# A change to a kernel

A Trainium2 kernel in raw Bass. Each change is traced through the code before it is run; then its result is given, and at the end why.

## The inputs

From the reference program:

~~~python
D_MODEL = 1024
BATCH = 1
SEQ = 1024
DEPTH = 1
D_HEAD = 64
N_HEADS_TOTAL = D_MODEL // D_HEAD
D_MIX = N_HEADS_TOTAL * D_HEAD
N_HEADS_DSA = N_HEADS_TOTAL // 2
N_HEADS_FOX = N_HEADS_TOTAL - N_HEADS_DSA
N_IDX_HEADS = 4
D_IDX = 64
TOP_K_MAX = 256
ROPE_THETA = 500000.0
ROT_DIM = D_HEAD // 4
ROT_DIM_IDX = D_IDX // 4
D_FF = ((8 * D_MODEL // 3 + 255) // 256) * 256
BLOCK_Q_FOX = 128
BLOCK_Q_DSA = 64
N_MOD = 6
RMS_EPS = 1e-6
SPLIT_SIZES = (
    N_HEADS_DSA * D_HEAD,
    N_HEADS_DSA * D_HEAD,
    N_HEADS_DSA * D_HEAD,
    N_IDX_HEADS * D_IDX,
    D_IDX,
    N_IDX_HEADS,
    N_HEADS_FOX * D_HEAD,
    N_HEADS_FOX * D_HEAD,
    N_HEADS_FOX * D_HEAD,
    N_HEADS_FOX,
)
D_IN = int(sum(SPLIT_SIZES))
SPLIT_POINTS = [int(v) for v in np.cumsum(SPLIT_SIZES)[:-1]]
kernel_name = "hymba_dsa_fox_adaln_block"
_drawn_inputs = setup_inputs
def setup_inputs(seed: int = 0) -> dict:
    key = jax.random.key(seed)
    ks = jax.random.split(key, 16)
    f32 = jnp.float32
    nrm = lambda k, shape, s: jax.random.normal(k, shape, f32) * s
    x = jax.random.normal(ks[0], (BATCH, SEQ, D_MODEL), f32)
    c = jax.random.normal(ks[1], (BATCH, D_MODEL), f32)
    offset = jax.random.randint(ks[2], (BATCH, 1), 0, 1024, dtype=jnp.int32)
    positions = (offset + jnp.arange(SEQ, dtype=jnp.int32)[None, :]).astype(jnp.int32)
    return {
        "x": x,
        "c": c,
        "positions": positions,
        "ada_w": nrm(ks[3], (DEPTH, D_MODEL, N_MOD * D_MODEL), 0.5 * D_MODEL ** -0.5),
        "ada_b": nrm(ks[4], (DEPTH, N_MOD * D_MODEL), 0.02),
        "norm_attn_g": 1.0 + nrm(ks[5], (DEPTH, D_MODEL), 0.02),
        "w_in": nrm(ks[6], (DEPTH, D_MODEL, D_IN), D_MODEL ** -0.5),
        "b_forget": 2.0 + nrm(ks[7], (DEPTH, N_HEADS_FOX), 0.5),
        "dsa_norm_g": 1.0 + nrm(ks[8], (DEPTH, N_HEADS_DSA * D_HEAD), 0.02),
        "fox_norm_g": 1.0 + nrm(ks[9], (DEPTH, N_HEADS_FOX * D_HEAD), 0.02),
        "w_out": nrm(ks[10], (DEPTH, D_MIX, D_MODEL), D_MIX ** -0.5),
        "norm_ffn_g": 1.0 + nrm(ks[11], (DEPTH, D_MODEL), 0.02),
        "w_gate": nrm(ks[12], (DEPTH, D_MODEL, D_FF), D_MODEL ** -0.5),
        "w_up": nrm(ks[13], (DEPTH, D_MODEL, D_FF), D_MODEL ** -0.5),
        "w_down": nrm(ks[14], (DEPTH, D_FF, D_MODEL), D_FF ** -0.5),
        "final_norm_g": 1.0 + nrm(ks[15], (D_MODEL,), 0.02),
    }
def setup_inputs(seed=0):
    import zlib
    import numpy as np
    out = dict(_drawn_inputs(seed))
    spreads = {}
    factors = {'norm_attn_g': 4.594,
     'dsa_norm_g': 8.0,
     'fox_norm_g': 8.0,
     'norm_ffn_g': 8.0,
     'final_norm_g': 2.867}
    for name, (base, spread) in spreads.items():
        noise = np.random.default_rng([zlib.crc32(name.encode()), seed]).standard_normal(out[name].shape)
        drawn = base * np.exp(spread * noise) if base else spread * noise
        out[name] = __import__('jax').numpy.asarray(drawn.astype(out[name].dtype))
    for name, factor in factors.items():
        out[name] = (out[name] * factor).astype(out[name].dtype)
    return out
~~~

## The kernel

This version passes the check below. Parts that the changes do not touch are left out, as marked.

~~~python
from contextlib import ExitStack
import numpy as np
import concourse.bass as bass
from concourse import mybir
F32 = mybir.dt.float32
F32R = mybir.dt.float32r
I32 = mybir.dt.int32
ALU = mybir.AluOpType
ACT = mybir.ActivationFunctionType
P = 128
SEQ = 1024
D = 1024
TT = SEQ // P
KT = D // P
DH = 64
NH = 8
IH = 4
ROT = DH // 4
HALF = ROT // 2
# ... lines 20 to 25 left out
BANK = 512
GW = NH * DH
# ... lines 28 to 40 left out
CHUNK_COL = [COL_IDX, COL_FOX, COL_FOX + GW, COL_FOX + 2 * GW, 0, GW, 2 * GW]
NC = len(CHUNK_COL)
PIECES = 4
N_PROJ = NC * PIECES
N_OUT = KT
FIRST_TOPK = TOPK // P
UNITS = 2 * NH * TT
# ... lines 48 to 50 left out
    order = [("front",), ("angles",)] + [("tile", 0, t) for t in range(TT // 2 + 2, TT)]
# ... lines 52 to 55 left out
    step, at = 0, first_score + COUNT_TILE
# ... lines 57 to 64 left out
    for ch in range(1, NC):
# ... lines 66 to 84 left out
MOD_AT = [(hd, t) for hd, tiles in MOD_TILES.items() for t in tiles]
MOD_SLOT = [n % 2 if n < 4 else (n + 2) % 4 if n < 28 else 2 + n % 2 for n in range(4 * KT)]
# ... lines 87 to 101 stand in the diff
QK_BASE = {1: 0, 2: 1, 4: 2, 5: 3}
ANGLE_UNITS = [TT + 5, TT + 6, 2 * TT + 5, 2 * TT + 6]
ROPE_HEADS = (4, 5, 6)
REPS = P // HALF
PAIRS = FT // 2
# ... lines 107 to 112 left out
def products():
    order = []
# ... lines 115 to 126 left out
N_SLOT = 7
# ... lines 128 to 131 left out
DOWN = ["5", "1", "3", "2", "4", "7", "6"]
# ... lines 133 to 141 left out
DOWN_SUMS = [m for m in range(N_DOWN) if RIGHT[DOWN[m // PAIRS]][1]]
GA_BASE = 4 * [16] + 2 * [8 * (N_PROJ - PIECES)]
GB_BASE = 4 * [32] + 2 * [8 * KT]
# ... lines 145 to 151 stand in the diff
    return slice(0, BANK) if t < TT // 2 else slice(BANK, D)
DOWN_BY_V = [m for m in DOWN_SUMS if m % PAIRS % 3 == 1]
SEM_USED = 1
COPIED_OUT = {0: (2, 2), 1: (9, 1), 3: (13, 1)}
LATE_DOWN = 4
def halves(n):
# ... lines 158 to 172 stand in the diff
    ada_w, ada_b, w_in, w_out = ada_w[0], ada_b[0], w_in[0], w_out[0]
    w_gate, w_up, w_down = w_gate[0], w_up[0], w_down[0]
    qk_dram = nc.dram_tensor("qk_scratch", (len(TURNED), GW, SEQ), F32, kind="Internal").ap()
    v_dram = nc.dram_tensor("v_scratch", (len(VALUES), SEQ, GW), F32, kind="Internal").ap()
    cum_dram = nc.dram_tensor("cum_scratch", (2, NH, SEQ), F32, kind="Internal").ap()
    x1_dram = nc.dram_tensor("x1_scratch", (SEQ, D), F32, kind="Internal").ap()
    g2_dram = nc.dram_tensor("g2_scratch", (1, D), F32, kind="Internal").ap()
# ... lines 180 to 185 stand in the diff
        def alloc(stack, name, shape, dt=F32):
            return stack.enter_context(nc.sbuf_tensor(name, shape, dt))
        def at(kb, name, shape, dt=F32):
            with ExitStack() as s:
                if kb:
                    alloc(s, f"below_{name}", [P, int(kb * 256)])
                return alloc(s, name, shape, dt)
        ident = alloc(ctx, "ident", [P, P])
# ... lines 194 to 237 left out
        kbi = at(200, "kbi", [P, SEQ], F32R)
        marks_c = at(160, "marks_c", [P, 2, SEQ])
# ... lines 240 to 253 stand in the diff
        CQ = at(104, "CQ", [P, 2, SEQ], F32R)
        CK = at(112, "CK", [P, 2, SEQ], F32R)
        strip = at(120, "strip", [P, SEQ])
        junk = at(124, "junk", [P, BANK])
        nmin = at(126, "nmin", [P, UNITS])
# ... lines 259 to 273 stand in the diff
        XL = [at(kb, f"XL{i}", [P, KT // 2, BANK], F32R) for i, kb in enumerate((188, 148, 172))]
# ... lines 275 to 290 left out
        fgr = at(192, "fgr", [P, D])
        sq2 = at(196, "sq2", [P, D])
# ... lines 293 to 298 stand in the diff
        vec_in = sem("vec_in")
# ... lines 300 to 312 left out
        qkv_in = [sem(f"qkv_in{i}") for i in range(2)]
        ckb_in = [sem(f"ckb_in{i}") for i in range(2)]
        mod_bias_in = sem("mod_bias_in")
# ... lines 316 to 337 left out
        w_ready = sem("w_ready")
# ... lines 339 to 365 left out
        qk_hi = sem("qk_hi")
        k_lo = sem("k_lo")
        q_lo = sem("q_lo")
        strip_ok = sem("strip_ok")
        cq_ready = vec_ok
        md_ms = sem("md_ms")
        md_done = sem("md_done")
        qk_pe = sem("qk_pe")
        lg_done = sem("lg_done")
        ex_done = sem("ex_done")
        tp_pe = sem("tp_pe")
# ... lines 377 to 382 stand in the diff
        md_ev = sem("md_ev")
# ... lines 384 to 401 left out
        g2_out = sem("g2_out")
# ... lines 403 to 441 left out
        count = [0, 0]
# ... lines 443 to 450 left out
        def _(sp):
            def load_piece(n):
# ... lines 453 to 459 left out
                src = w_in[2 * j * P:(2 * j + 2) * P, :].rearrange("(a p) n -> p a n", p=P)
# ... lines 461 to 468 left out
            def load_vec(row, vec):
                rows = vec.shape[0] // P
# ... lines 471 to 488 left out
            sp.dma_start(posi[:], positions.rearrange("(t p) -> t p", p=P)).then_inc(pos_in, 16)
# ... lines 490 to 508 stand in the diff
            def rope_rows(i):
                rows = qk_dram[2:4].rearrange("c (h d) s -> (c h) d s", d=DH)
                return rows[:, i * HALF:(i + 1) * HALF, :]
            def load_cum(hd):
                if hd >= 2:
                    sp.wait_ge(qk_pe, TT * (hd - 1))
                sp.dma_start(CK[DH:DH + 2, hd % 2, :].bitcast(F32), cum_dram[:, hd, :]).then_inc(ckb_in[hd % 2], 16)
                sp.dma_start(CQ[DH + 2:DH + 4, hd % 2, :].bitcast(F32), cum_dram[:, hd, :]).then_inc(ckb_in[hd % 2], 16)
            for ch in range(1, NC):
                if ch == 5:
                    for i in range(2):
# ... lines 520 to 534 stand in the diff
                    if ch in TURNED:
                        f, half = divmod(t, 2)
                        dst = qk_dram[QK_BASE[ch], f * P:(f + 1) * P, half * BANK:(half + 1) * BANK]
                    else:
                        dst = v_dram[VALUES.index(ch), t * P:(t + 1) * P, :]
# ... lines 540 to 545 stand in the diff
            def load_mod(n):
                i, k = divmod(n, KT)
                if MOD_PREV[n] is not None:
                    sp.wait_ge(md_done, MOD_PREV[n] + 1)
                elif n == 0:
                    sp.wait_ge(tk_done, TT - FIRST_TOPK)
                elif MOD_SLOT[n] == 2:
# ... lines 553 to 570 stand in the diff
                    sp.wait_ge(qk_pe, TT)
# ... lines 572 to 583 left out
                if hd in (12, 13):
# ... lines 585 to 613 stand in the diff
                sp.dma_start(O[:, t, :], x[t * P:(t + 1) * P, :]).then_inc(x_tile[t], 16)
            sp.wait_ge(g2_out, 16)
            load_ff(0, 1, 1)
            for t in range(TT):
                sp.wait_ge(x1_ok, 2 * t + 2)
                sp.dma_start(x1_dram[t * P:(t + 1) * P, :], O[:, t, :]).then_inc(x_tile[t], 16)
            sp.wait_ge(h2_pe, 2 * TT)
            load_ff(0, 1, 0)
            def load_down(m):
# ... lines 623 to 635 left out
                for e, part in enumerate(RIGHT[form][0:2]):
                    if part:
                        row, col = (2 * j + part[0]) * P, part[1] * BANK
# ... lines 639 to 680 left out
        def _(pool):
# ... lines 682 to 697 left out
            def split(n, hi, lo, src, inc=1, rounded=False):
                if not rounded:
                    pool.tensor_copy(hi, src).then_inc(w_hi, inc)
                pool.wait_ge(w_hi, n + 1)
                return pool.tensor_tensor(lo, src, hi.bitcast(F32), ALU.subtract)
            for n in range(N_PROJ):
# ... lines 704 to 715 left out
                held = raw0[:, n, 0:2 * w] if ch == 0 else raw[:, n % 2, 0:2 * w]
# ... lines 717 to 719 left out
            pool.memset(CQ[DH:DH + 4].bitcast(F32), 1.0).then_inc(strip_ok, 1)
            pool.wait_ge(strip_ok, 1)
            pool.memset(CK[DH:DH + 4].bitcast(F32), -1.0).then_inc(strip_ok, 1)
            pool.wait_ge(strip_ok, 2)
            pool.memset(strip[:, 0:SEQ - P], 0.0).then_inc(strip_ok, 1)
            pool.tensor_copy(strip[:, SEQ - P:], causal[:]).then_inc(strip_ok, 1)
            def prepare(hd):
                b, i = hd % 2, 0 if hd == 0 else 2 - hd % 2
# ... lines 728 to 745 stand in the diff
                    pool.wait_ge(rope_d, 2)
                    for i in range(2):
                        pool.tensor_tensor(RX[i][:], RX[i][:], cos[:], ALU.mult).then_inc(rope_d, 1)
                else:
                    pool.wait_ge(rope_d, 4)
# ... lines 751 to 769 stand in the diff
            prepare(1)
            for i, angle in enumerate((cosT, sinT)):
                pool.tensor_copy(spread[i][:], angle[:].unsqueeze(2).to_broadcast([P, TT, REPS, HALF])).then_inc(spread_ok, 1)
# ... lines 773 to 786 stand in the diff
            def arrived(i, mat, form):
# ... lines 788 to 844 left out
        def _(act):
# ... lines 846 to 962 left out
            def evac_group(g):
                n = group_no[g]
                act.wait_ge(tp_pe, n + 1)
                src = PS[:, 4 + n % 2, :]
                if g[0] == "C":
                    i, half = divmod(g[1], 2)
                    if g[1] == 0:
                        for e in range(2):
                            act.wait_ge(stage_out[e], 16 * (NC - 1) * TT // 2)
                        act.wait_ge(marks_free, 1)
                    act.copy(turnF[i][:, half * BANK:(half + 1) * BANK], src).then_inc(tp_ev, 1)
# ... lines 974 to 989 stand in the diff
                act.activation(LP[:, u % 3, 0:n], LP[:, u % 3, 0:n], ACT.Exp, bias=nmin[:, u:u + 1], scale=-1.0,
                               accum_out=sums[:, u:u + 1]).then_inc(ex_done, 1)
            def roots(kind):
# ... lines 993 to 999 stand in the diff
                if s in MOD_UNITS:
# ... lines 1001 to 1015 stand in the diff
            def root2(t):
# ... lines 1017 to 1019 left out
                act.activation(xn2[:, t % 2, :], O[:, t, :], ACT.Square, accum_out=stat[:, 0, t:t + 1]).then_inc(h2_sq, 1)
                act.wait_ge(h2_sq, t + 1)
                act.activation(stat[:, 1, t:t + 1], stat[:, 0, t:t + 1], ACT.Sqrt, bias=epsc[:],
                               scale=1.0 / D).then_inc(h2_root, 1)
# ... lines 1024 to 1174 left out
        def _(dve):
# ... lines 1176 to 1318 left out
            def count(t, op, limit):
                if n_tk >= 2:
                    dve.wait_ge(tk_st, n_tk - 1)
                did(dve.tensor_scalar(marks[0][:, n_tk % 2, 0:P * (t + 1)], view(t), limit, 0.0, op, ALU.add,
                                      accum_out=col(0, t)))
# ... lines 1324 to 1421 left out
            choice = choose()
# ... lines 1423 to 1429 stand in the diff
            for t in range(FIRST_TOPK, TT):
# ... lines 1431 to 1433 left out
            dve.tensor_tensor(fg[:, 3, :], fg[:, 2, :], fg[:, 1, :], ALU.subtract).then_inc(fg_v, 1)
# ... lines 1435 to 1451 left out
            def biased(u):
# ... lines 1453 to 1464 left out
                dve.wait_ge(qk_pe, u + 1)
                b = 2 * (u % 2)
# ... lines 1467 to 1490 stand in the diff
                v = O[:, t, col:col + width]
# ... lines 1492 to 1500 left out
            LATE = 2 * DH
            dve.wait_ge(pj_pe, NC * TT)
# ... lines 1503 to 1511 stand in the diff
                if hd == 14:
# ... lines 1513 to 1515 left out
                if hd == 13 and t == 5:
                    dve.wait_ge(yroot, 1)
                    dve.reciprocal(rstd[:, 1, TT:2 * TT], stat[:, 3, TT:2 * TT]).then_inc(yrstd, 1)
# ... lines 1519 to 1521 left out
                advance(CHOICE_LATE.get(s, 0))
            def y_low(g):
# ... lines 1524 to 1540 stand in the diff
            for g in range(KT // 2, KT // 2 + 2):
                y_low(g)
            dve.wait_ge(yroot, 2)
            dve.reciprocal(rstd[:, 1, 0:TT], stat[:, 3, 0:TT]).then_inc(yrstd, 1)
# ... lines 1545 to 1554 left out
            def halves_of(t):
                half, tt = divmod(t, TT // 2)
                rows, cols = slice(t * P, (t + 1) * P), slice(tt * P, (tt + 1) * P)
# ... lines 1558 to 1773 left out
        def _(pe):
# ... lines 1775 to 1855 left out
            def index_scores(t, half):
                n = P * (t + 1)
                for h in range(half * IH // 2, (half + 1) * IH // 2):
# ... lines 1859 to 1865 left out
                    for b, w in halves(n):
                        dst = PS[:, 4 + 2 * (si % 2) + b // BANK, 0:w]
# ... lines 1868 to 1878 left out
            for step in PROJ_ORDER:
# ... lines 1880 to 1889 left out
                elif step[0] == "angles":
                    pe.wait_ge(pos_row, 1)
                    pe.wait_ge(nt_act, 2 * KT)
                    pe.wait_ge(nt_hi_a, KT)
# ... lines 1894 to 1907 stand in the diff
                        last = pe.matmul(dst[:, j % 4:j % 4 + 1], mod23[:, j // KT, (j % KT) * P:(j % KT + 1) * P], ones[:, 0:1],
                                         start=True, stop=True)
                    last.then_inc(tp_pe, 1)
                    return
                if g[0] == "C":
                    i, half = divmod(g[1], 2)
                    pe.wait_ge(spread_ok, SPREAD_OK + i + 1)
                    srcs = [spread[i][:, 4 * half + e, :, :].rearrange("p a d -> p (a d)") for e in range(4)]
                else:
                    u, b = g[1], g[2]
                    pe.wait_ge(ex_done, u + 1)
                    first, w = halves(P * (u % TT + 1))[b]
                    srcs = [LP[:, u % 3, first + i * P:first + (i + 1) * P] for i in range(w // P)]
                for i, src in enumerate(srcs):
                    last = pe.transpose(dst[:, i * P:(i + 1) * P], src, ident[:])
                last.then_inc(tp_pe, 1)
            def logits(u):
# ... lines 1925 to 1937 left out
                for b, w in halves(P * (t + 1)):
                    dst = PS[:, 2 * (u % 2) + b // BANK, 0:w]
                    pe.matmul(dst, q, KA[i][:, b:b + w], start=True, stop=False)
                    if hd < NH:
                        last = pe.matmul(dst, CQ[0:DH + 4, hd % 2, t * P:(t + 1) * P], CK[0:DH + 4, hd % 2, b:b + w],
                                         start=False, stop=True)
# ... lines 1944 to 1965 stand in the diff
                    turn(("C", ANGLE_UNITS.index(s)))
                if s in MOD_UNITS:
                    turn(("M", MOD_GROUP[MOD_UNITS.index(s)]))
# ... lines 1969 to 1983 stand in the diff
                    if q == 2 * TT - 1 and k in WO_LAST:
# ... lines 1985 to 1987 left out
            for g, (k, half) in enumerate(Y_GROUPS):
# ... lines 1989 to 1992 left out
                if g == KT + KT // 2:
                    for q in range(2, 4):
# ... lines 1995 to 2001 stand in the diff
                    last = pe.transpose(PS[:, 4 + g % 4, i * P:(i + 1) * P], O[:, 4 * half + i, k * P:(k + 1) * P], ident[:])
# ... lines 2003 to 2113 left out
def kernel(**inputs):
# ... lines 2115 to 2120 left out
    for name in _INS:
        a = _np.ascontiguousarray(inputs[name])
        arrays[f"in_{name}_dram"] = a
        args.append(nc.dram_tensor(f"in_{name}_dram", a.shape, _mybir.dt.from_np(a.dtype), kind="ExternalInput").ap())
    args.append(nc.dram_tensor("out_dram", (1, SEQ, D), _mybir.dt.float32, kind="ExternalOutput").ap())
# ... lines 2126 to 2128 left out
~~~

## The check

Each version is built for the chip and then run in the instruction-level simulator with its race detector on. The run must end, and the outputs must be finite and agree with the reference within bounds. A version can fail by a data race, a semaphore race, a deadlock, NaN or inf, wrong values, a read of memory that it has not written, or a refusal by the build. The simulator fills memory that was never written with NaN and refuses most reads of bytes that still belong to an earlier tile. The race detector takes semaphore waits and drains, with what follows from them, as order. Queue order serves between TensorE's matmuls and transposes, except in the row-tile case below; on another engine it does not order a compute instruction's write after an earlier compute instruction's read, whatever the distance. It also counts as data races, when nothing orders them, two engines on one PSUM bank and 32-partition quadrant, reads included; two matmuls from different row tiles of one tiling mode into one bank and quadrant; and two Pool instructions in which different Q7 cores both read or both write the same 16 partitions, the cores being counted from each operand's start partition. A wait on an engine's compute instruction covers its earlier compute instructions. Most reads of SBUF or PSUM bytes last written under another tensor's name are refused, padding included.

## Change 1, to the kernel above

~~~diff
--- before.py
+++ after.py
@@ -87,15 +87,24 @@
 MOD_PREV = [max((m for m in range(n) if MOD_SLOT[m] == MOD_SLOT[n]), default=None) for n in range(4 * KT)]
 MOD_USES = [MOD_SLOT[:n + 1].count(MOD_SLOT[n]) for n in range(4 * KT)]
 MOD_BASE = (0, 0, 2, 2)
-V_PARTS = 4
-V_HEADS = {5: 2, 9: 3}
-WO_HEAD = [12, 12, 13, 13, 13, 14, 14, 14]
+V_PARTS = 2
+PAIR = 2 * TT
+N_PAIR = NH
+N_GROUP = TT // 2
+VALUE_AT = {PAIR * p + at: (p, g) for p in range(N_PAIR) for g, at in enumerate((12, 14, 16, 18))}
+EVAC_AT = {PAIR * p + at: (p, half) for p in range(N_PAIR) for half, at in enumerate((15, 19))}
+BACK_AT = {PAIR * p + at: (p, half) for p in range(N_PAIR) for half, at in enumerate((16, 20))}
+NORM_AT = {PAIR * p + at: (p, half) for p in range(N_PAIR) for half, at in enumerate((17, 21))}
+LAST_STEP = PAIR * (N_PAIR - 1) + 21
+LAST_BACK = ("O", N_PAIR - 1, 1)
+WO_ORDER = [0, 1, 4, 5, 6, 7, 3, 2]
+WO_HEAD = {0: 12, 1: 12, 4: 13, 5: 13, 6: 14, 7: 14}
 WO_LAST = (0, 1)
 Y_GROUPS = [(k, half) for ks in (range(KT // 2, KT), range(KT // 2)) for half in range(2) for k in ks]
 CHOICE_OPS = 8
 CHOICE_EARLY = 5 * CHOICE_OPS
-MOD_UNITS = [12 * TT + 4, 12 * TT + 5, 13 * TT + 4, 13 * TT + 5, 14 * TT + 3, 14 * TT + 4, 14 * TT + 5, 14 * TT + 6]
-MOD_GROUP = (0, 1, 4, 5, 6, 7, 2, 3)
+MOD_UNITS = [9 * TT + 3, 9 * TT + 4, 12 * TT + 4, 12 * TT + 5, 13 * TT + 4, 13 * TT + 5, 14 * TT + 5, 14 * TT + 6]
+MOD_GROUP = (4, 5, 0, 1, 6, 7, 2, 3)
 MOD_NEEDS = {0: 8, 1: 8, 2: 32, 3: 32, 4: 16, 5: 16, 6: 24, 7: 24}
 TURNED = (1, 2, 4, 5)
 VALUES = (3, 6)
@@ -145,7 +154,7 @@
 GB_TARGET = []
 for _m in range(N_DOWN):
     GB_TARGET.append((GB_TARGET[_m - DOWN_RAW_B] if _m >= DOWN_RAW_B else GB_BASE[_m]) + (32 if _m in DOWN_SUMS else 16))
-GU_BASE = dict(zip(DOWN, 2 * [8 * (NC - 1) * TT] + [16 * MOD_SLOT.count(0), 16 * MOD_SLOT.count(1)] + 2 * [32 * V_PARTS] + [16]))
+GU_BASE = dict(zip(DOWN, 2 * [8 * (NC - 1) * TT] + [16 * MOD_SLOT.count(0), 16 * MOD_SLOT.count(1)] + 2 * [64 * V_PARTS] + [16]))
 def done_first(t):
     return slice(BANK, D) if t < TT // 2 else slice(0, BANK)
 def done_last(t):
@@ -158,15 +167,19 @@
     return [(b, min(BANK, n - b)) for b in range(0, n, BANK)]
 def transposes_plan():
     order = []
-    for s in range(UNITS + 2):
-        hd, t = divmod(s, TT)
+    for s in range(LAST_STEP):
         if s in ANGLE_UNITS:
             order.append(("C", ANGLE_UNITS.index(s)))
         if s in MOD_UNITS:
             order.append(("M", MOD_GROUP[MOD_UNITS.index(s)]))
-        if s >= 2:
+        if 2 <= s < UNITS + 2:
             order += [("T", s - 2, b) for b in range(len(halves(P * ((s - 2) % TT + 1))))]
+        if s in BACK_AT:
+            order.append(("O", *BACK_AT[s]))
     return order
+def pair_cols(p):
+    first = GW + p * 2 * DH if p < N_PAIR // 2 else (p - N_PAIR // 2) * 2 * DH
+    return slice(first, first + 2 * DH)
 def build(nc, x, c, positions, ada_w, ada_b, norm_attn_g, w_in, b_forget, dsa_norm_g, fox_norm_g,
           w_out, norm_ffn_g, w_gate, w_up, w_down, final_norm_g, out):
     x, c, positions, out = x[0], c[0], positions[0], out[0]
@@ -180,6 +193,11 @@
     gu_dram = nc.dram_tensor("gu_scratch", (len(DOWN), PAIRS, P, BANK), F32, kind="Internal").ap()
     plan = transposes_plan()
     group_no = {g: n for n, g in enumerate(plan)}
+    ev_count = {g: sum(e[0] != "O" for e in plan[:n + 1]) for n, g in enumerate(plan)}
+    back_count = {g: sum(e[0] == "O" for e in plan[:n + 1]) for n, g in enumerate(plan)}
+    n_ev = sum(e[0] != "O" for e in plan)
+    def turn_bank(g):
+        return 6 if g == LAST_BACK else 4 + group_no[g] % 2
     with ExitStack() as ctx:
         def sem(name):
             return ctx.enter_context(nc.semaphore(name))
@@ -240,14 +258,15 @@
         rot = at(196, "rot", [P, 4, TT * (IH + 1) * HALF])
         O = at(0, "O", [P, TT, D])
         g1b = at(32, "g1b", [P, D])
-        g2b = at(36, "g2b", [P, D])
         QT = [at(kb, f"QT{i}", [P, SEQ], F32R) for i, kb in enumerate((180, 40, 52))]
         KA = [at(kb, f"KA{i}", [P, SEQ], F32R) for i, kb in enumerate((184, 44, 56))]
         KB = [at(kb, f"KB{i}", [P, SEQ], F32R) for i, kb in enumerate((188, 48, 60))]
         LP = at(64, "LP", [P, 3, SEQ])
-        PT = at(76, "PT", [P, 2, SEQ])
+        pt_a = [at(203, "PTa0", [P, 2 * P]), at(36, "PTa1", [P, 7 * P]), at(92, "PTa2", [P, 8 * P]), at(76, "PTa3", [P, 15 * P])]
+        pt_a_rest = {0: (1, at(39.5, "PTa0r", [P, P])), 2: (4, at(201.5, "PTa2r", [P, 3 * P]))}
+        pt_b = [at(196, "PTb0", [P, 11 * P]), at(148, "PTb1", [P, 15 * P])]
         mod23 = at(84, "mod23", [P, 2, D])
-        spread = [at(92, "spread0", [P, TT, REPS, HALF]), at(192, "spread1", [P, TT, REPS, HALF])]
+        spread = [at(88, "spread0", [P, TT, REPS, HALF]), at(192, "spread1", [P, TT, REPS, HALF])]
         marks_d = at(96, "marks_d", [P, 2, SEQ])
         adar = at(96, "adar", [P, 2, D])
         adax = at(156, "adax", [P, 2, D])
@@ -259,15 +278,16 @@
         sums = at(126.5, "sums", [P, UNITS])
         rinv = at(127, "rinv", [P, UNITS])
         modc = at(127.5, "modc", [P, 2 * KT])
-        Qd = [at(172, "Qd0", [P, SEQ]), at(148, "Qd1", [P, SEQ])]
-        Kd = [at(176, "Kd0", [P, SEQ]), at(152, "Kd1", [P, SEQ])]
+        Qd = at(172, "Qd", [P, SEQ])
+        Kd = at(176, "Kd", [P, SEQ])
         turnF = [at(156, "turnF0", [P, SEQ]), at(160, "turnF1", [P, SEQ])]
         RX = [at(180, "RX0", [P, SEQ]), at(184, "RX1", [P, SEQ])]
         RT = [at(188, "RT0", [P, SEQ]), at(192, "RT1", [P, SEQ])]
-        Vn = [at(196, "Vn0", [P, TT, 4 * DH]), at(164, "Vn1", [P, TT, 4 * DH])]
+        Vn = [at(164, "Vn0", [P, TT, 2 * DH]), at(168, "Vn1", [P, TT, 2 * DH])]
+        wo_late = {3: at(120, "wolate3", [P, D]), 2: at(52, "wolate2", [P, D])}
         yh = at(40, "yh", [P, KT, SEQ], F32R)
         yl = at(72, "yl", [P, KT, SEQ], F32R)
-        wo = [at(kb, f"wo{k}", [P, 2, D], F32R) for k, kb in enumerate((104, 112, 180, 188, 196, 156, 172, 148))]
+        wo = [at(kb, f"wo{k}", [P, 2, D], F32R) for k, kb in enumerate((104, 112, 148, 196, 180, 188, 156, 172))]
         F = [at(120, "F0", [P, KT, BANK]), at(0, "F1", [P, KT, BANK])]
         xn2 = at(136, "xn2", [P, 2, D])
         XH = [at(kb, f"XH{i}", [P, KT // 2, BANK], F32R) for i, kb in enumerate((180, 196, 156))]
@@ -293,6 +313,21 @@
         def wsl(n):
             return (wh if n % 8 < 4 else wl)[:, n % 4, 0, :], (wh if n % 8 < 4 else wl)[:, n % 4, 1, :]
         PS = ctx.enter_context(nc.psum_tensor("PS", [P, 8, BANK], F32))
+        def pt_home(hd, g, j):
+            if hd % 2:
+                return pt_b[g % 2], 0
+            first, rest = pt_a_rest.get(g, (TT, None))
+            return (rest, first) if j >= first else (pt_a[g], 0)
+        def pt_write(hd, t, j0, j1):
+            home, first = pt_home(hd, t // 2, j0)
+            at0 = (j0 - first) * 2 * P + (1 - t % 2) * P
+            if j1 - j0 == 1:
+                return home[:, at0:at0 + P]
+            return home[:, at0:at0 + (2 * (j1 - j0) - 1) * P].rearrange("p (j c) -> p j c", c=P)[:, ::2, :]
+        def pt_read(hd, g, j):
+            home, first = pt_home(hd, g, j)
+            at0 = (j - first) * 2 * P
+            return home[:, at0:at0 + (2 * P if j <= 2 * g else P)]
         def mod_weights(n):
             slot = MOD_SLOT[n]
             return (adar, adax)[slot // 2][:, slot % 2, :]
@@ -377,6 +412,7 @@
         tp_ev = sem("tp_ev")
         pv_pe = sem("pv_pe")
         rv_ok = sem("rv_ok")
+        ot_ok = sem("ot_ok")
         on_done = sem("on_done")
         wo_in = [sem(f"wo_in{i}") for i in range(2)]
         ysum = sem("ysum")
@@ -490,19 +526,20 @@
             sp.dma_start(bfor[:], b_forget[0:1, :].to_broadcast([P, NH])).then_inc(bfor_in, 16)
             for n in range(PIECES, 2 * PIECES):
                 load_piece(n)
-            def load_values(g, part):
-                cols = slice((g % 2) * 4 * DH, (g % 2 + 1) * 4 * DH)
-                tiles = slice(part * TT // V_PARTS, (part + 1) * TT // V_PARTS)
-                if g >= 2 and part == 0:
-                    sp.wait_ge(pv_pe, 4 * (g - 1) * TT)
-                src = v_dram[g // 2].rearrange("(t p) n -> p t n", p=P)[:, tiles, cols]
-                sp.dma_start(Vn[g % 2][:, tiles, :], src).then_inc(qkv_in[g % 2], 16)
+            def load_values(p):
+                cols = slice((p % 4) * 2 * DH, (p % 4 + 1) * 2 * DH)
+                if p >= 2:
+                    sp.wait_ge(pv_pe, N_GROUP * (p - 1))
+                for part in range(V_PARTS):
+                    tiles = slice(part * TT // V_PARTS, (part + 1) * TT // V_PARTS)
+                    src = v_dram[p // 4].rearrange("(t p) n -> p t n", p=P)[:, tiles, cols]
+                    sp.dma_start(Vn[p % 2][:, tiles, :], src).then_inc(qkv_in[p % 2], 16)
             def load_qk(hd):
                 b, first, row = hd % 2, 0 if hd < NH else 2, hd % NH * DH
-                if hd >= 2:
-                    sp.wait_ge(k_lo, hd - 1)
-                    sp.wait_ge(q_lo, hd - 1)
-                for i, dst in enumerate((Qd[b], Kd[b])):
+                if hd >= 1:
+                    sp.wait_ge(k_lo, hd)
+                    sp.wait_ge(q_lo, hd)
+                for i, dst in enumerate((Qd, Kd)):
                     for half in range(2):
                         sp.dma_start(dst[half * DH:(half + 1) * DH, :],
                                      qk_dram[first + i, row:row + DH, :]).then_inc(qk_in[b], 16)
@@ -520,15 +557,11 @@
                         sp.wait_ge(stage_out[i], 16 * 3 * TT // 2)
                     sp.wait_ge(sc_pe, IH * (TT - FIRST_TOPK))
                     load_qk(0)
-                    for part in range(V_PARTS):
-                        load_values(0, part)
                 if ch == 6:
                     sp.wait_ge(strip_ok, 4)
                     sp.wait_ge(cum_out, 16)
                     load_cum(0)
                     load_cum(1)
-                    sp.wait_ge(w_ready, N_PROJ)
-                    load_qk(1)
                 for t in range(TT):
                     q = TT * (ch - 1) + t
                     sp.wait_ge(pj_ev, TT * ch + t + 1)
@@ -540,6 +573,8 @@
                     sp.dma_start(dst, stage[:, q % 2, :]).then_inc(stage_out[q % 2], 16)
                     if t < PIECES and ch + 1 < NC:
                         load_piece(PIECES * (ch + 1) + t)
+                    if ch == 6 and t == 4:
+                        load_qk(1)
                 if ch == 4:
                     sp.wait_ge(cumT_ok, 2)
                     sp.dma_start(cum_dram.rearrange("a h (t p) -> (h t) a p", p=P), cumT[:].bitcast(F32)).then_inc(cum_out, 16)
@@ -553,18 +588,24 @@
                     sp.wait_ge(rope_d, 4)
                 sp.dma_start(mod_weights(n), ada_w[k * P:(k + 1) * P, (2 + i) * D:(3 + i) * D]
                              ).then_inc(mod_in[MOD_SLOT[n]], 16)
-            def load_out(k):
-                if k >= 2:
-                    sp.wait_ge(w_ready, N_PROJ + k - 1)
+            def load_out(e):
+                k = WO_ORDER[e]
+                if k in wo_late:
+                    sp.wait_ge(w_ready, N_PROJ + e - 1)
+                    sp.wait_ge(qk_pe, (2 * NH - 1) * TT)
+                    sp.dma_start(wo_late[k][:], w_out[k * P:(k + 1) * P, :]).then_inc(wo_in[e % 2], 16)
+                    return
+                if e >= 2:
+                    sp.wait_ge(w_ready, N_PROJ + e - 1)
                 else:
-                    sp.wait_ge(md_done, max(n for n in range(4 * KT) if MOD_SLOT[n] == k) + 1)
-                sp.dma_start(adar[:, k % 2, :], w_out[k * P:(k + 1) * P, :]).then_inc(wo_in[k % 2], 16)
+                    sp.wait_ge(md_done, max(n for n in range(4 * KT) if MOD_SLOT[n] == e) + 1)
+                sp.dma_start(adar[:, e % 2, :], w_out[k * P:(k + 1) * P, :]).then_inc(wo_in[e % 2], 16)
             for i in range(2):
                 sp.wait_ge(stage_out[i], 16 * (NC - 1) * TT // 2)
             sp.wait_ge(pj_pe, NC * TT)
             sp.wait_ge(marks_free, 1)
-            for part in range(V_PARTS):
-                load_values(1, part)
+            load_values(0)
+            load_values(1)
             n_mod = 0
             for hd in range(2 * NH - 2):
                 if hd == 1:
@@ -585,29 +626,30 @@
                     load_out(2 * (hd - 12))
                     load_out(2 * (hd - 12) + 1)
                 load_qk(hd + 2)
-                if hd == 2:
-                    sp.wait_ge(md_ms, 3)
-                    for i, dst in enumerate((g1b[0:1, :], mod23[0:1, 0, :], mod23[0:1, 1, :], g2b[0:1, :])):
+                if hd % 2 and hd >= 3:
+                    load_values((hd + 1) // 2)
+                if hd == 3:
+                    sp.wait_ge(md_ms, 2)
+                    for i, dst in enumerate((g1b[0:1, :], mod23[0:1, 0, :], mod23[0:1, 1, :])):
                         sp.dma_start(dst, ada_b[(2 + i) * D:(3 + i) * D].rearrange("(a n) -> a n", a=1)
                                      ).then_inc(mod_bias_in, 16)
-                part = 0
+                if hd == 9:
+                    sp.wait_ge(md_ms, 3)
+                    sp.dma_start(mod23[0:1, 0, :], ada_b[5 * D:6 * D].rearrange("(a n) -> a n", a=1)).then_inc(mod_bias_in, 16)
                 while n_mod < sum(h <= hd + 1 for h, _ in MOD_AT):
                     load_mod(n_mod)
                     n_mod += 1
-                    if hd in V_HEADS and part < V_PARTS:
-                        load_values(V_HEADS[hd], part)
-                        part += 1
             for k in range(4, KT):
                 load_out(k)
-            sp.wait_ge(pv_pe, UNITS)
+            sp.wait_ge(pv_pe, N_PAIR * N_GROUP)
             def load_ff(i, mat, n):
                 col = (2 * i + n) * P
                 src = (w_gate, w_up)[mat][:, col:col + P].rearrange("(k p) n -> p k n", p=P)
                 sp.dma_start(rawf[mat][n][:], src).then_inc(rawf_in[mat][n], 16)
             load_ff(0, 0, 1)
             load_ff(0, 0, 0)
-            sp.wait_ge(tp_ev, group_no[("M", 3)] + 1)
-            sp.dma_start(g2_dram, g2b[0:1, :]).then_inc(g2_out, 16)
+            sp.wait_ge(tp_ev, ev_count["M", 3])
+            sp.dma_start(g2_dram, mod23[0:1, 0, :]).then_inc(g2_out, 16)
             for t in range(TT):
                 if t % 4 == 0:
                     sp.wait_ge(yt_pe, 12 + t)
@@ -728,18 +770,18 @@
                 pool.wait_ge(qk_in[b], 64 * (hd // 2 + 1))
                 if hd >= 2:
                     pool.wait_ge(qk_pe, TT * (hd - 1))
-                pool.tensor_copy(QT[i][:], Qd[b][:]).then_inc(qk_hi, 1)
-                pool.tensor_copy(KA[i][:], Kd[b][:]).then_inc(qk_hi, 1)
+                pool.tensor_copy(QT[i][:], Qd[:]).then_inc(qk_hi, 1)
+                pool.tensor_copy(KA[i][:], Kd[:]).then_inc(qk_hi, 1)
                 if hd < NH:
-                    pool.tensor_copy(CQ[0:DH, b, :], Qd[b][0:DH, :]).then_inc(cq_ready, 1)
+                    pool.tensor_copy(CQ[0:DH, b, :], Qd[0:DH, :]).then_inc(cq_ready, 1)
                 pool.wait_ge(qk_hi, 2 * hd + 2)
                 low, rows = (CK[0:DH, b, :], slice(0, DH)) if hd < NH else (KB[i][:], slice(0, P))
-                pool.tensor_tensor(low, Kd[b][rows, :], KA[i][rows, :].bitcast(F32), ALU.subtract).then_inc(k_lo, 1)
+                pool.tensor_tensor(low, Kd[rows, :], KA[i][rows, :].bitcast(F32), ALU.subtract).then_inc(k_lo, 1)
             def rotate(part):
                 cos, sin = turnF
                 if part == 0:
                     pool.wait_ge(rx_in, RX_IN)
-                    pool.wait_ge(tp_ev, group_no[("C", 3)] + 1)
+                    pool.wait_ge(tp_ev, ev_count["C", 3])
                     for i in range(2):
                         pool.tensor_tensor(RT[i][:], RX[i][:], sin[:], ALU.mult).then_inc(rope_d, 1)
                 elif part == 1:
@@ -751,19 +793,21 @@
                     pool.tensor_tensor(RX[0][:], RX[0][:], RT[1][:], ALU.subtract).then_inc(rope_d, 1)
                     pool.tensor_tensor(RX[1][:], RX[1][:], RT[0][:], ALU.add).then_inc(rope_d, 1)
             def split_out(k):
-                pool.wait_ge(wo_in[k % 2], 16 * (k // 2 + 1))
+                e = WO_ORDER.index(k)
+                pool.wait_ge(wo_in[e % 2], 16 * (e // 2 + 1))
                 if k < 2:
                     pool.wait_ge(qk_pe, NH * TT)
-                elif k in (2, 3):
+                elif k in (4, 5):
                     pool.wait_ge(rope_out, ROPE_OUT)
-                elif k == 4:
-                    pool.wait_ge(pv_pe, 12 * TT)
-                elif k == 5:
+                elif k == 6:
                     pool.wait_ge(md_done, 4 * KT)
+                elif k == 7:
+                    pool.wait_ge(k_lo, 2 * NH)
+                    pool.wait_ge(q_lo, 2 * NH)
                 else:
-                    pool.wait_ge(k_lo, 9 + k)
-                    pool.wait_ge(q_lo, 9 + k)
-                split(N_PROJ + k, wo[k][:, 0, :], wo[k][:, 1, :], adar[:, k % 2, :]).then_inc(w_ready, 1)
+                    pool.wait_ge(pv_pe, N_PAIR * N_GROUP - (k == 3))
+                src = wo_late[k][:] if k in wo_late else adar[:, e % 2, :]
+                split(N_PROJ + e, wo[k][:, 0, :], wo[k][:, 1, :], src).then_inc(w_ready, 1)
             pool.wait_ge(cumT_ok, 2)
             prepare(0)
             pool.wait_ge(pj_pe, NC * TT)
@@ -773,14 +817,19 @@
             for hd in range(2 * NH):
                 if 1 <= hd and hd + 1 < 2 * NH:
                     prepare(hd + 1)
-                    if hd == 1:
-                        for dst in (g1b, g2b, mod23):
-                            pool.memset(dst[:], 0.0).then_inc(md_ms, 1)
                     if hd + 1 in ROPE_HEADS:
                         rotate(ROPE_HEADS.index(hd + 1))
-                for k in range(KT):
-                    if WO_HEAD[k] == hd:
+                    if hd == 3:
+                        for dst in (g1b, mod23):
+                            pool.memset(dst[:], 0.0).then_inc(md_ms, 1)
+                    if hd == 9:
+                        pool.wait_ge(tp_ev, ev_count["M", 5])
+                        pool.memset(mod23[:, 0, :], 0.0).then_inc(md_ms, 1)
+                for k in WO_ORDER:
+                    if WO_HEAD.get(k) == hd:
                         split_out(k)
+            for k in WO_ORDER[-len(wo_late):]:
+                split_out(k)
             def left(i, mat, quadrant):
                 n, kh = quadrant
                 return rawf[mat][n][:, kh * KT // 2:(kh + 1) * KT // 2, :]
@@ -974,16 +1023,33 @@
                 elif g[0] == "M":
                     i = g[1]
                     if i < 4:
-                        act.copy((g1b, g2b)[i // 2][:, (i % 2) * BANK:(i % 2 + 1) * BANK], src).then_inc(tp_ev, 1)
+                        act.copy((g1b[:], mod23[:, 0, :])[i // 2][:, (i % 2) * BANK:(i % 2 + 1) * BANK], src).then_inc(tp_ev, 1)
                     else:
                         part = slice(4 * (i - 4), 4 * (i - 3))
                         act.copy(modc[:, part], src[:, 0:4]).then_inc(tp_ev, 1)
                 else:
                     u, b = g[1], g[2]
-                    w = halves(P * (u % TT + 1))[b][1]
-                    if u >= 2 and b == 0:
-                        act.wait_ge(pv_pe, u - 1)
-                    act.copy(PT[:, u % 2, b * BANK:b * BANK + w], src[:, 0:w]).then_inc(tp_ev, 1)
+                    hd, t = divmod(u, TT)
+                    p, e = hd // 2, t // 2
+                    first, w = halves(P * (t + 1))[b]
+                    if hd % 2 == 0:
+                        held = N_GROUP * (p - 1) + e + 1
+                    else:
+                        held = N_GROUP * p + e - 1 if e >= 2 else N_GROUP * (p - 1) + e + 3
+                    if held > 0:
+                        act.wait_ge(pv_pe, held)
+                    j0, j1 = first // P, (first + w) // P
+                    if hd % 2 == 0 and t == 1:
+                        act.copy(pt_write(hd, t, 0, 1), src[:, 0:P])
+                        act.copy(pt_write(hd, t, 1, 2), src[:, P:2 * P]).then_inc(tp_ev, 1)
+                    elif j1 - j0 == 1:
+                        act.copy(pt_write(hd, t, j0, j1), src[:, 0:w]).then_inc(tp_ev, 1)
+                    else:
+                        act.copy(pt_write(hd, t, j0, j1), src[:, 0:w].rearrange("p (j c) -> p j c", c=P)).then_inc(tp_ev, 1)
+            def evac_output(p, half):
+                act.wait_ge(pv_pe, N_GROUP * p + 2 * half + 2)
+                act.copy(O[:, 4 * half:4 * half + 4, pair_cols(p)], PS[:, 6 + half, :].rearrange("p (t c) -> p t c", c=P)
+                         ).then_inc(ot_ok, 1)
             def expo(u):
                 n = P * (u % TT + 1)
                 act.wait_ge(lg_done, u + 1)
@@ -993,7 +1059,7 @@
                 act.wait_ge(ysum, TT if kind else 3 * TT + 1)
                 act.activation(stat[:, 3, kind * TT:(kind + 1) * TT], stat[:, 2, kind * TT:(kind + 1) * TT], ACT.Sqrt,
                                bias=epsc[:], scale=1.0 / GW).then_inc(yroot, 1)
-            for s in range(UNITS + 2):
+            for s in range(LAST_STEP):
                 hd, t = divmod(s, TT)
                 if s in ANGLE_UNITS:
                     evac_group(("C", ANGLE_UNITS.index(s)))
@@ -1001,15 +1067,18 @@
                     evac_group(("M", MOD_GROUP[MOD_UNITS.index(s)]))
                 if s == 13 * TT + 2:
                     roots(1)
-                if s >= 2:
+                if 2 <= s < UNITS + 2:
                     for b in range(len(halves(P * ((s - 2) % TT + 1)))):
                         evac_group(("T", s - 2, b))
+                if s in EVAC_AT:
+                    evac_output(*EVAC_AT[s])
                 if s < UNITS:
                     expo(s)
-            act.wait_ge(w_ready, N_PROJ + N_OUT)
+            act.wait_ge(w_ready, N_PROJ + N_OUT - len(wo_late))
             for g, (k, half) in enumerate(Y_GROUPS):
                 if g == KT:
                     roots(0)
+                    act.wait_ge(w_ready, N_PROJ + N_OUT)
                 cols = slice(half * BANK, (half + 1) * BANK)
                 act.wait_ge(yt_pe, g + 1)
                 act.activation(yh[:, k, cols], PS[:, 4 + g % 4, :], ACT.Identity, scale=gains[:, 1, k:k + 1]).then_inc(yt_hi, 1)
@@ -1423,7 +1492,7 @@
             def query_lo(hd):
                 q = QT[0 if hd == 0 else 2 - hd % 2]
                 dve.wait_ge(qk_hi, 2 * hd + 2)
-                dve.tensor_tensor(q[DH:P, :], Qd[hd % 2][DH:P, :], q[DH:P, :].bitcast(F32), ALU.subtract).then_inc(q_lo, 1)
+                dve.tensor_tensor(q[DH:P, :], Qd[DH:P, :], q[DH:P, :].bitcast(F32), ALU.subtract).then_inc(q_lo, 1)
             def advance(steps):
                 for _ in range(steps):
                     next(choice, None)
@@ -1467,24 +1536,29 @@
                 v = PS[:, b:b + 2, :].rearrange("p a b -> p (a b)")[:, 0:n]
                 dve.tensor_tensor_reduce(out=LP[:, u % 3, 0:n], in0=v, in1=bias, scale=1.0, scalar=3e38,
                                          op0=ALU.add, op1=ALU.min, accum_out=nmin[:, u:u + 1]).then_inc(lg_done, 1)
-            sums_of = [g1b[:], mod23[:, 0, :], mod23[:, 1, :], g2b[:]]
+            sums_of = [g1b[:], mod23[:, 0, :], mod23[:, 1, :], mod23[:, 0, :]]
             def modulation(n):
                 i, k = divmod(n, KT)
                 if n == 0:
+                    dve.wait_ge(mod_bias_in, 48)
+                elif i == 3 and k == 0:
                     dve.wait_ge(mod_bias_in, 64)
                 dve.wait_ge(mod_in[MOD_SLOT[n]], MOD_BASE[MOD_SLOT[n]] + 16 * MOD_USES[n])
                 if n >= 1:
                     dve.wait_ge(md_done, n)
                 dve.scalar_tensor_tensor(out=sums_of[i], in0=mod_weights(n), scalar=cact[:, k:k + 1], in1=sums_of[i],
                                          op0=ALU.mult, op1=ALU.add).then_inc(md_done, 1)
-            def normalise(hd):
-                col = GW + hd * DH if hd < NH else (hd - NH) * DH
-                units = slice(hd * TT, (hd + 1) * TT)
-                dve.wait_ge(pv_pe, (hd + 1) * TT)
-                dve.reciprocal(rinv[:, units], sums[:, units]).then_inc(rv_ok, 1)
-                dve.wait_ge(rv_ok, hd + 1)
-                dve.tensor_tensor(O[:, :, col:col + DH], PS[:, 6 + hd % 2, :].rearrange("p (t d) -> p t d", t=TT),
-                                  rinv[:, units].unsqueeze(2).to_broadcast([P, TT, DH]), ALU.mult).then_inc(on_done, 1)
+            def normalise(p, half):
+                g = ("O", p, half)
+                tiles = slice(4 * half, 4 * half + 4)
+                dve.wait_ge(tp_pe, group_no[g] + 1)
+                r, of = (v[:, PAIR * p:PAIR * (p + 1)].rearrange("p (a t) -> p a t", a=2)[:, :, tiles] for v in (rinv, sums))
+                dve.reciprocal(r, of).then_inc(rv_ok, 1)
+                dve.wait_ge(rv_ok, back_count[g])
+                dve.tensor_tensor(O[:, tiles, pair_cols(p)].rearrange("p t (a d) -> p t a d", a=2),
+                                  PS[:, turn_bank(g), :].rearrange("p (t a d) -> p t a d", t=4, a=2),
+                                  r.rearrange("p a t -> p t a").unsqueeze(3).to_broadcast([P, 4, 2, DH]), ALU.mult
+                                  ).then_inc(on_done, 1)
             def square(t, col, width, part):
                 if part != (1, 0) or t:
                     dve.wait_ge(ysum, n_sq[0])
@@ -1503,9 +1577,9 @@
             for s in range(UNITS):
                 hd, t = divmod(s, TT)
                 biased(s)
-                if t == 3 and hd >= 1:
-                    normalise(hd - 1)
-                if t == 5 and hd + 1 < 2 * NH:
+                if s in NORM_AT:
+                    normalise(*NORM_AT[s])
+                if t == 4 and hd + 1 < 2 * NH:
                     query_lo(hd + 1)
                 if hd == 12:
                     square(t, GW, GW, (2, 1))
@@ -1524,17 +1598,20 @@
                 k, half = Y_GROUPS[g]
                 cols = slice(half * BANK, (half + 1) * BANK)
                 dve.wait_ge(yt_hi, g + 1)
+                if k == 3:
+                    dve.wait_ge(g2_out, 16)
                 dve.scalar_tensor_tensor(out=yl[:, k, cols], in0=PS[:, 4 + g % 4, :], scalar=gains[:, 1, k:k + 1],
                                          in1=yh[:, k, cols].bitcast(F32), op0=ALU.mult, op1=ALU.subtract).then_inc(yt_lo, 1)
-            normalise(2 * NH - 1)
+            normalise(N_PAIR - 1, 0)
+            normalise(N_PAIR - 1, 1)
             for g in range(KT // 2):
                 y_low(g)
-            dve.wait_ge(on_done, 2 * NH)
+            dve.wait_ge(on_done, 2 * N_PAIR)
             for t in range(TT):
                 square(t, GW - LATE, LATE, (4, 0))
             dve.wait_ge(ysum, n_sq[0])
             dve.tensor_tensor(stat[:, 2, 0:TT], stat[:, 2, 0:TT], stat[:, 4, 0:TT], ALU.add).then_inc(ysum, 1)
-            dve.wait_ge(tp_ev, group_no[("M", 3)] + 1)
+            dve.wait_ge(tp_ev, ev_count["M", 3])
             dve.tensor_copy(shiftB[:, 1, :], modc[:, 0:KT]).then_inc(md_ev, 1)
             dve.scalar_tensor_tensor(out=scaleA[:, 1, :], in0=modc[:, KT:2 * KT], scalar=1.0, in1=gains[:, 2, :],
                                      op0=ALU.add, op1=ALU.mult).then_inc(md_ev, 1)
@@ -1894,14 +1971,26 @@
                     pe.transpose(PS[:, 7, 0:TT], posr[:], ident[0:TT, 0:TT]).then_inc(pos_pe, 1)
             def turn(g):
                 n = group_no[g]
-                if n >= 2:
-                    pe.wait_ge(tp_ev, n - 1)
-                dst = PS[:, 4 + n % 2, :]
+                held = ("O", N_PAIR - 1, 0) if g == LAST_BACK else plan[n - 2] if n >= 2 else None
+                if g == LAST_BACK:
+                    pe.wait_ge(ot_ok, 2 * N_PAIR - 1)
+                elif held and held[0] == "O":
+                    pe.wait_ge(on_done, back_count[held])
+                elif held:
+                    pe.wait_ge(tp_ev, ev_count[held])
+                dst = PS[:, turn_bank(g), :]
+                if g[0] == "O":
+                    p, half = g[1], g[2]
+                    pe.wait_ge(ot_ok, 2 * p + half + 1)
+                    for i in range(4):
+                        last = pe.transpose(dst[:, i * P:(i + 1) * P], O[:, 4 * half + (i ^ 1), pair_cols(p)], ident[:])
+                    last.then_inc(tp_pe, 1)
+                    return
                 if g[0] == "M":
                     i = g[1]
                     pe.wait_ge(md_done, MOD_NEEDS[i])
                     if i < 4:
-                        src = (g1b, g2b)[i // 2][:, (i % 2) * BANK:(i % 2 + 1) * BANK]
+                        src = (g1b[:], mod23[:, 0, :])[i // 2][:, (i % 2) * BANK:(i % 2 + 1) * BANK]
                         pe.matmul(dst, ones[:], src, start=True, stop=True).then_inc(tp_pe, 1)
                         return
                     for j in range(4 * (i - 4), 4 * (i - 3)):
@@ -1944,22 +2033,23 @@
                     else:
                         last = pe.matmul(dst, q, KB[i][:, b:b + w], start=False, stop=True)
                 last.then_inc(qk_pe, 1)
-            def values(u):
-                hd, t = divmod(u, TT)
-                pe.wait_ge(tp_ev, group_no[("T", u, len(halves(P * (t + 1))) - 1)] + 1)
-                if t == 0:
-                    pe.wait_ge(qkv_in[(hd // 4) % 2], 16 * V_PARTS * (hd // 8 + 1))
-                    if hd >= 2:
-                        pe.wait_ge(on_done, hd - 1)
-                cols = slice((hd % 4) * DH, (hd % 4 + 1) * DH)
+            def values(p, g):
+                t = 2 * g + 1
+                pe.wait_ge(tp_ev, ev_count["T", PAIR * p + TT + t, len(halves(P * (t + 1))) - 1])
+                if g == 0:
+                    pe.wait_ge(qkv_in[p % 2], 16 * V_PARTS * (p // 2 + 1))
+                if p >= 1 and g % 2 == 0:
+                    pe.wait_ge(ot_ok, 2 * p - 1 + g // 2)
                 for j in range(t + 1):
-                    last = pe.matmul(PS[:, 6 + hd % 2, t * DH:(t + 1) * DH], PT[:, u % 2, j * P:(j + 1) * P],
-                                     Vn[(hd // 4) % 2][:, j, cols], start=j == 0, stop=j == t)
+                    n = 2 * P if j < t else P
+                    for a in range(2):
+                        rows = slice(a * DH, (a + 1) * DH)
+                        last = pe.matmul(PS[rows, 6 + g // 2, (g % 2) * 2 * P:(g % 2) * 2 * P + n], Vn[p % 2][:, j, rows],
+                                         pt_read(2 * p + a, g, j), start=j == 0, stop=j == t)
                 last.then_inc(pv_pe, 1)
             pe.wait_ge(cumT_ok, 2)
             pe.wait_ge(sign_cnt, len(SIGN_TILES) * BISECT)
-            for s in range(UNITS + 3):
-                hd, t = divmod(s, TT)
+            for s in range(LAST_STEP):
                 if s < UNITS:
                     logits(s)
                 if s in ANGLE_UNITS:
@@ -1969,15 +2059,18 @@
                 if 2 <= s < UNITS + 2:
                     for b in range(len(halves(P * ((s - 2) % TT + 1)))):
                         turn(("T", s - 2, b))
-                if s >= 3:
-                    values(s - 3)
-            pe.wait_ge(tp_ev, len(plan))
+                if s in BACK_AT:
+                    turn(("O", *BACK_AT[s]))
+                if s in VALUE_AT:
+                    values(*VALUE_AT[s])
+            pe.wait_ge(tp_ev, n_ev)
+            pe.wait_ge(on_done, 2 * N_PAIR - 1)
             def out_part(q, ks, first, last):
                 rows = slice(q // 2 * P, (q // 2 + 1) * P)
                 cols = slice(q % 2 * BANK, (q % 2 + 1) * BANK)
                 for k in ks:
                     if q == 0:
-                        pe.wait_ge(w_ready, N_PROJ + k + 1)
+                        pe.wait_ge(w_ready, N_PROJ + WO_ORDER.index(k) + 1)
                     hi, lo = wo[k][:, 0, :], wo[k][:, 1, :]
                     done = three(PS[:, q % 4, :], (yh[:, k, rows], yl[:, k, rows]), (hi[:, cols], lo[:, cols]),
                                  first and k == ks[0], last and k == ks[-1])
@@ -1995,7 +2088,7 @@
                         out_part(q, fox_rows, True, False)
                 pe.wait_ge(yn_ok, TT if k >= KT // 2 else TT + 4 * (half + 1))
                 if g == 2:
-                    pe.wait_ge(on_done, 2 * NH)
+                    pe.wait_ge(on_done, 2 * N_PAIR)
                 if g >= 4:
                     pe.wait_ge(yt_lo, g - 3)
                 for i in range(4):
~~~

### Trace

1. Hunks in order.
- Constants: values go to head pairs (PAIR 16, 4 groups per pair). EVAC_AT, BACK_AT, NORM_AT, WO_ORDER and the M-group steps are new.
- `GU_BASE`: Vn counts become 64 * V_PARTS.
- `transposes_plan`: "O" groups are added.
- Counts: `ev_count`, `back_count`, `turn_bank`.
- Buffers: g2b goes, PT becomes pt_a/pt_b, spread0 moves to 88, Qd/Kd become single, Vn sits at 164/168, `wo_late` at 120/52, `wo` is reordered.
- `pt_home`, `pt_write`, `pt_read`; semaphore `ot_ok`.
- SP: load_values, load_qk, load_out, bias rows, g2 source.
- Pool: prepare, split_out, memsets.
- ACT: PT evacuation, `evac_output`.
- DVE: modulation, `normalise(p, half)`, query_lo at t == 4, a g2_out wait.
- PE: turn, values, final waits.

2. Do the PT homes hold what is written? Even head, g=0: j=0 takes 2P in PTa0 and j=1 takes P in PTa0r; t=1 uses two copies. g=1 needs 7P. g=2 has j 0..3 = 8P, then j=4,5 = 3P in PTa2r. g=3 needs 15P. Odd heads need 11P and 15P at most. Bytes: PTa1 36-39.5, PTa0r 39.5-40, PTa3 76-83.5, PTb1 148-155.5, PTb0 196-201.5, PTa2r 201.5-203, PTa0 203-204 KiB. The old Vn0 also ended at 204, so the top does not grow.

3. Is every block read by `values` written? For g=1, t=3: j=0..2 read 2P and j=3 reads P. Tile 3 writes even block slots for j 0..3 and tile 2 writes odd ones for j 0..2. All are covered. The matmul output is [64, 256] at partitions 0 or 64, bank 6 + g // 2. Start on j=0 clears the bank's bits only on that head's quadrants, after the bank's earlier group has finished, so no partial sum is lost.

4. PT reuse. Even head, e: `held` = 4(p-1)+e+1, the same group of the previous pair. Odd head, e=2: 4p+1, which is group 0, done at step 16p+12; the evacuation is at 16p+14. For e=0 it is 4(p-1)+3, group 2, the last user of pt_b[0]. Each count names the last reader and is issued earlier, so neither race nor cycle arises.

5. Output path, pair 0. values g=0,1 at steps 12,14; ACT copies bank 6 at 15 after pv_pe >= 2; PE turns at 16 after ot_ok >= 1; DVE normalises at 17 after tp_pe. The swap `i ^ 1` matches the odd tile being first in each 2P. Rewriting bank 6 for pair 1 waits ot_ok >= 1, and bank 7 waits >= 2. Last pair: `LAST_BACK` goes to bank 6 after ot_ok >= 15. Order holds at both ends.

6. Banks 4/5: can a T group overwrite an O group before DVE reads it? n-2 being O selects `on_done`. After O(0,0), T(15,1) waits on_done 1. DVE reaches that at s=17 after biased(17), whose logits PE has already issued at step 17. The wait is met. Bank parity is the same in `turn`, `evac_group` and `turn_bank`.

7. Single Qd/Kd: load_qk(hd) waits k_lo >= hd and q_lo >= hd, so all readers of head hd-1 are finished. Does load_qk(1) at ch 6, t 4 stall SP? It needs query_lo(0), whose call is in left-out lines; the cycle cannot be shown. Later, load_qk(hd+2) needs query_lo(hd+1) at step 8hd+4, which needs the earlier load.

8. mod23[:, 0] for g2: Pool waits ev_count M5 (step 76), memsets, SP waits md_ms 3, loads the bias row, and DVE waits 64 before n=24. M2/M3 then read it. yl k=3 at 84-88 overlaps it, and DVE waits g2_out there. spread0 (88-92) is under mod23, whose memset follows rotate(0) with its wait for C3. MOD_TILES is left out, so whether md_done 16 is reached by step 75 cannot be checked.

9. wo buffers. wo0/1 wait for fox logits; wo4/5 for rope_out; wo6 for md_done 32; wo7 for k_lo and q_lo 16. wo3 (196-204) waits pv_pe 31, past group 2, the last user of PTb0 and PTa2r. wo2 (148) waits 32. yh k=3 is 52-56, under wolate2; ACT waits for the full w_ready at g == KT before k 0..3. These are ordered.

10. Who else owns the `wo_late` bytes? wolate2 at 52 is QT[2], last used by head 14; `sp.wait_ge(qk_pe, (2 * NH - 1) * TT)` = 120 covers logits 0..119. wolate3 at 120-124 is exactly `strip`. When is strip last read? It is zeros with `causal` in the last P columns, the additive mask for any n. Fox heads need it. For DSA heads the printed top-k loops run over `range(FIRST_TOPK, TT)`, and sc_pe counts IH * (TT - FIRST_TOPK), so tiles 0 and 1 have no scores and still need a causal mask, n=128 and 256. `causal` alone is one block wide. The bias choice in `biased` is left out, but strip is the only printed mask that fits.

11. Numbers for that: head 15, t=0,1 are units 120 and 121. DVE's biased(120) waits qk_pe 121. load_out(6), k=3, waits w_ready N_PROJ+5 (reached with the k=6 split in Pool's hd 14) and qk_pe 120. The DMA into 120 KiB may therefore start when logits 119 finish, before biased(120) and (121) read strip. No wait joins that DMA to lg_done 121 or 122. The write is unordered with those reads. Before the change nothing was loaded over strip until pv_pe UNITS.

12. Weighing: the PT slots, bank rotation and output transposes close by their counts. The likely failure is the wolate3 DMA over `strip` while head 15's first two tiles still need it: a data race, with damaged masks as its consequence. It rests on an unprinted bias choice, so some doubt remains, as with the unseen query_lo(0) and MOD_TILES. The forecast is a data race.

Verdict before the run: it fails with a data race (chance of passing: 40 in 100).

### Result

The version passed the check. It also gave the right result on a Trainium2 chip.

## Why change 1 passed

A near version failed with a semaphore race:

~~~text
SemaphoreRace: SP (I-463) increments semaphore 202:wo_in0 from 48 to 64 and is not ordered after Pool (I-1545)'s wait for it >= 48, which can be met by SP (I-459) (incremented it to 48) and also by this update: on hardware the wait may pass after either.
~~~

From that version to this one:

~~~diff
--- before.py
+++ after.py
@@ -592,4 +592,5 @@
                 k = WO_ORDER[e]
                 if k in wo_late:
+                    sp.wait_ge(w_ready, N_PROJ + e - 1)
                     sp.wait_ge(qk_pe, (2 * NH - 1) * TT)
                     sp.dma_start(wo_late[k][:], w_out[k * P:(k + 1) * P, :]).then_inc(wo_in[e % 2], 16)
~~~

The fragile place is `wo_in[e % 2]`. Four `w_out` loads share `wo_in0`: entries 0, 2, 4 and 6 of `WO_ORDER`, raising it to 16, 32, 48 and 64. Entry 4 (k=6) is taken by Pool with `pool.wait_ge(wo_in[e % 2], 16 * (e // 2 + 1))`, a wait for 48. Entry 6 (k=3) goes to `wo_late`, not to the `adar` slot, so its bytes alone do not require that split to be finished.

`sp.wait_ge(w_ready, N_PROJ + e - 1)` still holds entry 6 until `w_ready` reaches N_PROJ + 5. That comes only from entry 4's split, which follows Pool's wait for 48. Entry 7 is held the same way behind entry 5 on `wo_in1`.

The near version lacked that line in the `wo_late` branch. Its message names SP's increment from 48 to 64, unordered with Pool's wait for >= 48. The `qk_pe` wait does not stand in for it, since logits 0..119 do not follow Pool's wait for 48. The rule is the message's. The DMA page agrees: with two DMAs in flight on one semaphore, the later one's early completions can satisfy the earlier wait. The full run passed, on the chip too.

The trace in hindsight. Step 11 failed, on a guess made in step 10: "strip is the only printed mask that fits". It assumed that head 15's first two tiles read `strip`, though the bias choice in `biased` is not printed, and then counted a race from that. The overlap at 120 KiB and the qk_pe value 120 are right. The clean race-detector run indicates that `strip` has no unordered reader there; which mask those tiles use stays unprinted. The evidence offered for that late reader was inference, not a printed read, so it could not carry a certain race.

No step traced `wo_in`. Step 11 quoted the `w_ready` N_PROJ+5 wait only as a start time, and step 9 discussed buffer owners alone. Counting `wo_in[e % 2]` over e = 0, 2, 4, 6 against Pool's waits would have shown what that wait protects. The counts in steps 2 to 6 hold on recount.

To carry over. When a load is moved to a buffer of its own but keeps a shared completion semaphore, check that each increment still follows either the consumer's wait for the previous value or the increments which that wait counts, even where the bytes no longer need that order.
